# A change to a kernel

A Trainium2 kernel in Tile. Each change is traced through the code before it is run; then its result is given, and at the end why.

## The inputs

From the reference program:

~~~python
D_MODEL = 2048
BATCH = 1
SEQ = 128
DEPTH = 1
DEC_BATCH = 1
DEC_SEQ = 256
PAST_LEN = 128
GRID_W = 64
D_MIX = D_MODEL
D_HY = D_MIX // 2
HY_ORDER = 2
HY_SHORT = 3
HY_BANDS = 16
HY_EMB_DIM = 1 + 2 * HY_BANDS
HY_FILTER_HIDDEN = 64
HY_SIN_FREQ = 1.0
HY_WINDOW_SHIFT = 0.05
HY_DECAY_MIN = 3.07
HY_DECAY_MAX = 15.35
D_GDN = D_MIX - D_HY
GDN_HEADS = 8
GDN_DK = D_GDN // GDN_HEADS
GDN_DV = D_GDN // GDN_HEADS
GDN_SHORT = 3
GDN_CHUNK = 64
W_IN_COLS = 3 * D_HY + 4 * D_GDN + 4 * GDN_HEADS
D_FF = 5632
N_MOD = 9
RMS_EPS = 1e-6
POS_BASE = 10000.0
kernel_name = 'hyena_gdn_macaron_prefix_flow_step'
~~~

The reference program's inputs, by name, type and shape:

~~~text
x_prompt: float32 [1, 128, 2048]
x_sample: float32 [1, 256, 2048]
state_gdn: float32 [1, 1, 2, 8, 128, 128]
c: float32 [1, 2048]
c_ctx: float32 [2048]
ada_w: float32 [1, 2048, 18432]
ada_b: float32 [1, 18432]
norm_pre: float32 [1, 3, 2048]
norm_post: float32 [1, 3, 2048]
ffn_wg: float32 [1, 2, 2048, 5632]
ffn_wu: float32 [1, 2, 2048, 5632]
ffn_wd: float32 [1, 2, 5632, 2048]
w_in: float32 [1, 2048, 7200]
w_out: float32 [1, 2048, 2048]
hy_conv_w: float32 [1, 3, 3072]
hy_f_w1: float32 [1, 33, 64]
hy_f_b1: float32 [1, 64]
hy_f_w2: float32 [1, 64, 64]
hy_f_b2: float32 [1, 64]
hy_f_w3: float32 [1, 64, 4096]
hy_decay: float32 [1, 2, 1024]
hy_bias: float32 [1, 2, 1024]
hy_out_norm: float32 [1, 1024]
gdn_conv_w: float32 [1, 3, 3072]
gdn_a_log: float32 [1, 2, 8]
gdn_dt_bias: float32 [1, 2, 8]
gdn_o_norm: float32 [1, 128]
~~~

## The kernel

This version passes the check below. Parts that the changes do not touch are left out, as marked.

~~~python
import math
from contextlib import ExitStack
import numpy as np
import concourse.bass as bass
import concourse.tile as tile
from concourse import mybir
F32 = mybir.dt.float32
F32R = mybir.dt.float32r
BF16 = mybir.dt.bfloat16
AF = mybir.ActivationFunctionType
ALU = mybir.AluOpType
PSUM = bass.MemoryType.PSUM
DRAM = bass.MemoryType.DRAM
P = 128
D = 2048
KT = D // P
NP_ = 128
NS = 256
T = NP_ + NS
FF = 5632
NBLK = FF // 512
NMOD = 9
DH = 1024
HEADS = 8
EPS = 1e-6
GRID_W = 64
BANDS = 16
HID = 64
PE_ROWS = (0, 2, 3, 5, 7, 8, 10, 12, 13, 15)
LEVELS = (2, 4, 8, 16, 32, 64)
SEG = ((0, NP_), (NP_, T))
_IN = ["x_prompt", "x_sample", "state_gdn", "c", "c_ctx", "ada_w", "ada_b", "norm_pre", "norm_post",
# ... lines 33 to 35 left out
_OUT = [(1, NP_, D), (1, NS, D), (1, 1, 2, HEADS, 128, 128)]
def constants():
    f4 = np.float32
# ... lines 39 to 42 left out
    col = np.tile(np.arange(GRID_W, dtype=f4), rows)
# ... lines 44 to 51 left out
    ident = np.eye(P)
# ... lines 53 to 58 left out
    lv = np.zeros((P, len(LEVELS), 2, P))
    for a, s in enumerate(LEVELS):
        blk, half = i // (2 * s), (i // s) % 2
        for d in range(2):
            lv[:, a, d, :] = (blk[:, None] == blk[None, :]) & (half[:, None] == 1 - d) & (half[None, :] == d)
    one = np.zeros((P, 2, P))
    one[:, 0, :] = -1.0 * ((i[:, None] % 2 == 0) & (i[None, :] == i[:, None] + 1))
    one[:, 1, :] = -1.0 * ((i[:, None] % 2 == 1) & (i[None, :] == i[:, None] - 1))
    c["tri"] = np.concatenate([tri_f, tri_b, strict_f, strict_b], axis=1).astype(f4)
    c["lv"] = np.concatenate([one.reshape(P, -1), lv.reshape(P, -1)], axis=1).astype(f4)
    def dft(n):
        t = np.arange(n)
        f = np.arange(n)
        ang = 2.0 * math.pi * ((t[:, None] * f[None, :]) % (2 * n)) / (2 * n)
        alt = (-1.0) ** t
        im = -np.sin(ang)
        im[:, 0] = alt
        fwd = np.concatenate([np.cos(ang), im], axis=1)
        gr = np.cos(ang.T) / n
        gr[0] *= 0.5
        gi = -np.sin(ang.T) / n
        gi[0] = alt / (2 * n)
        return fwd, np.concatenate([gr, gi], axis=0)
# ... lines 82 to 86 left out
    feats, tt = [], []
# ... lines 88 to 97 left out
class Builder:
    def __init__(self, ctx, tc, ins, outs, dbg=None):
        self.ctx, self.tc, self.nc = ctx, tc, tc.nc
        self.I, self.O = ins, outs
        self.dbg = dbg or {}
        self.side, self.rate, self.credit = None, 0.0, 0.0
    def pool(self, stack, name, bufs=1, **kw):
        return stack.enter_context(self.tc.tile_pool(name=name, bufs=bufs, **kw))
    def dump(self, name, ap):
        if name in self.dbg:
            self.nc.sync.dma_start(out=self.dbg[name], in_=ap)
    def aux(self, name="aux"):
        return self.psa.tile([P, 512], F32, tag="aux", name=name)
    def acc(self):
        return self.psm.tile([P, T], F32, tag="mm", name="mm")
    def split(self, hi, lo, src):
        self.nc.scalar.copy(out=hi, in_=src)
        self.nc.vector.tensor_tensor(out=lo, in0=src, in1=hi, op=ALU.subtract)
    def unit(self, src, cols=256):
# ... lines 117 to 122 left out
        raw = self.wp.tile([P, 4, 256], F32, tag="raw", name="raw", bufs=3)
        self.nc.sync.dma_start(out=raw[:, :nk, :cols], in_=src.rearrange("(k p) n -> p k n", p=P))
        hi = self.wp.tile([P, 4, 256], F32R, tag="hi", name="hi", bufs=3)
        lo = self.wp.tile([P, 4, 256], F32R, tag="lo", name="lo", bufs=3)
        self.split(hi[:, :nk, :cols], lo[:, :nk, :cols], raw[:, :nk, :cols])
        return hi, lo
    def mm3(self, out, w, k, c, xh, xl, first, last):
        hi, lo = w
        t = self.nc.tensor
        t.matmul(out, hi[:, k, c], xh, start=first, stop=False)
        t.matmul(out, hi[:, k, c], xl, start=False, stop=False)
        t.matmul(out, lo[:, k, c], xh, start=False, stop=last)
    def proj(self, mats, xh, xl, order=(0, 1, 2, 3)):
        mats = [(m + (256,))[:3] for m in mats]
        res = [[self.acc() for _ in range(max(1, m[2] // P))] for m in mats]
        for a, kg in enumerate(order):
            us = [self.unit(w[kg * 512:kg * 512 + 512, c0:c0 + n], n) for w, c0, n in mats]
            for k in range(4):
                kk = kg * 4 + k
                for pts, u, m in zip(res, us, mats):
                    for n, pt in enumerate(pts):
                        wd = min(P, m[2])
                        self.mm3(pt[:wd], u, k, slice(n * P, n * P + wd), xh[:, kk], xl[:, kk],
                                 a == 0 and k == 0, a == len(order) - 1 and k == 3)
        return res
    def setup(self):
        nc, I = self.nc, self.I
        cst = self.cst
        base = cst.tile([P, 256], F32, name="base")
        nc.sync.dma_start(out=base, in_=I["base"])
        self.ident, self.ones = base[:, 0:P], base[:, P:2 * P]
        small = cst.tile([P, 4], F32, name="small")
# ... lines 155 to 158 left out
        self.sel = cst.tile([P, 4], F32, name="sel")
        self.pick = cst.tile([P, 2, 32], F32, name="pick")
# ... lines 161 to 166 left out
        mh = cst.tile([P, 16], F32, name="mh")
        nc.vector.memset(mh, -0.5)
        self.mhalf = mh
# ... lines 170 to 181 left out
        vec = cst.tile([P, tot], F32, name="vec")
        self.vec = {}
        o = 0
        with ExitStack() as st:
            rp = self.pool(st, "rows")
            rt = rp.tile([P, ng, P], F32, name="rt")
# ... lines 188 to 201 left out
        cs = cst.tile([P, KT, 32], F32, name="cs")
# ... lines 203 to 206 left out
        self.modT = cst.tile([P, NMOD, 2, KT], F32, name="modT")
        nc.vector.tensor_scalar(out=self.vec["gconv"], in0=self.vec["gconv"], scalar1=0.5, scalar2=None, op0=ALU.mult)
        nc.vector.tensor_scalar(out=self.vec["onorm"], in0=self.vec["onorm"], scalar1=0.5, scalar2=None, op0=ALU.mult)
    def load_x(self, x):
        nc, I = self.nc, self.I
        rows = NS // GRID_W
        with ExitStack() as st:
            pl = self.pool(st, "xl")
            po = pl.tile([P, 8 * (rows + GRID_W)], F32, tag="po", name="po")
# ... lines 216 to 218 left out
            for t in range(3):
                for hf in range(2):
                    c = slice(hf * DH, hf * DH + DH)
                    xt = pl.tile([P, DH], F32, tag="xt", name="xt", bufs=2)
# ... lines 223 to 239 left out
    def ada(self, m, pool, pe=(), acc=None):
# ... lines 241 to 244 left out
        if pe:
            pa = self.psm.tile([P, 512], F32, tag="mm", name="ada")
        if acc is not None:
            acc, extra = acc[:, :2], acc[:, 2]
        else:
            acc = pool.tile([P, 2, D], F32, tag="acc", name="acc", bufs=1)
        for kt in range(KT):
            for hf in range(2):
                if pe and (2 * kt + hf) % 6 < 2:
                    aw = extra[:, hf * DH:hf * DH + DH]
                else:
                    aw = pool.tile([P, DH], F32, tag="aw", name="aw", bufs=4 if pe else 2)
# ... lines 257 to 279 left out
        sb = pool.tile([P, 512], F32, tag="asb", name="asb", bufs=1)
        nc.scalar.copy(out=sb, in_=pa)
        pt = self.aux()
# ... lines 283 to 290 left out
    def drain_side(self):
        while self.side is not None:
            if next(self.side, self) is self:
                self.side = None
    def rms(self, pool, get, n, const, dim_tag):
        nc = self.nc
        ps = self.aux("sums")
        for i in range(n):
            sq = pool.tile([P, T], F32, tag="sq", name="sq", bufs=5)
# ... lines 300 to 302 left out
        sb = pool.tile([P, T], F32, tag="sq", name="ssb", bufs=5)
        nc.vector.tensor_copy(out=sb, in_=ps[:, :T])
        pt = self.aux("tok")
        for t in range(3):
            nc.tensor.matmul(pt[:, t:t + 1], sb[:, t * P:t * P + P], const, start=True, stop=True)
        r = pool.tile([P, 4], F32, tag="r4", name="r4", bufs=2)
# ... lines 309 to 311 left out
    def coef(self, pool, i):
        ab = pool.tile([P, 2, KT], F32, tag="ab", name="ab", bufs=2)
        g = self.vec["pre"][:, i * KT:i * KT + KT]
        for v in range(2):
            self.nc.vector.scalar_tensor_tensor(out=ab[:, v], in0=self.modT[:, 3 * i + 1, v], scalar=1.0, in1=g,
                                                op0=ALU.add, op1=ALU.mult)
        return ab
    def modulate(self, pool, i, k, ab, x, rb, hh, hl):
        nc = self.nc
        h = pool.tile([P, T], F32, tag="h", name="h", bufs=3)
        nc.vector.tensor_tensor(out=h, in0=x[:, k], in1=rb[:, :T], op=ALU.mult)
        for v, (a, b) in enumerate(SEG):
            nc.scalar.activation(out=h[:, a:b], in_=h[:, a:b], func=AF.Identity,
                                 bias=self.modT[:, 3 * i, v, k:k + 1], scale=ab[:, v, k:k + 1])
        self.split(hh[:, k], hl[:, k], h)
    def operands(self):
        return (self.big.tile([P, KT, T], F32R, tag="b24", name="hh"),
                self.big.tile([P, KT, T], F32R, tag="b24", name="hl"))
    def prenorm(self, pool, x, i):
        rb = self.rms(pool, lambda k: x[:, k], KT, self.c_d, "d")
        ab = self.coef(pool, i)
        hh, hl = self.operands()
        for k in range(KT):
            self.modulate(pool, i, k, ab, x, rb, hh, hl)
        return hh, hl
    def fold_start(self, pool, x, i, half, last=False):
        nc = self.nc
        pg = pool.tile([P, 2, KT], F32, tag="pg", name="pg", bufs=1)
# ... lines 340 to 344 left out
        if not last:
            for k in range(KT):
                sq = pool.tile([P, T], F32, tag="sq", name="sq", bufs=5)
                nc.scalar.activation(out=sq, in_=x[:, k], func=AF.Square)
                self.add_sum(3, k, sq)
    def add_sum(self, q, k, sq):
        self.nc.tensor.matmul(self.f["ps"][32 * q:32 * q + 32, :T], self.ones[:, :32], sq, start=k == 0, stop=k == KT - 1)
    def fold(self, k, y):
        nc, f = self.nc, self.f
        sq = f["pool"].tile([P, T], F32, tag="sq", name="sq", bufs=5)
# ... lines 355 to 360 left out
        xy = f["pool"].tile([P, T], F32, tag="sq", name="xy", bufs=5)
        nc.gpsimd.tensor_tensor(out=xy, in0=y, in1=f["x"][:, k], op=ALU.mult)
        sy = f["pool"].tile([P, T], F32, tag="sq", name="sy", bufs=5)
        nc.scalar.activation(out=sy, in_=y, func=AF.Square)
        return sums + [(1, k, xy), (2, k, sy)]
    def spread(self, r):
        rb = self.aux("rb")
        for t in range(3):
            self.nc.tensor.matmul(rb[:, t * P:t * P + P], r[:, t:t + 1].to_broadcast([P, P]), self.ident, start=True, stop=True)
        return rb
    def fold_end(self):
        nc, f = self.nc, self.f
        tt, ts, st = nc.vector.tensor_tensor, nc.vector.tensor_scalar, nc.vector.scalar_tensor_tensor
        n = 32 if f["last"] else P
        sb = f["pool"].tile([P, T], F32, tag="sq", name="ssb", bufs=5)
        nc.vector.tensor_copy(out=sb[:n], in_=f["ps"][:n, :T])
        pt = self.aux("tok")
# ... lines 378 to 380 left out
        r = f["pool"].tile([P, 3, 3], F32, tag="r3", name="r3", bufs=1)
        r1, r2, s = r[:, 0], r[:, 1], r[:, 2]
        ts(out=s, in0=m[:, :, 0], scalar1=EPS, scalar2=None, op0=ALU.add)
# ... lines 384 to 386 left out
        tt(out=s, in0=m[:, :, 2], in1=r1, op=ALU.mult)
        st(out=s, in0=m[:, :, 1], scalar=2.0, in1=s, op0=ALU.mult, op1=ALU.add)
        tt(out=s, in0=s, in1=r1, op=ALU.mult)
        st(out=s, in0=s, scalar=EPS, in1=m[:, :, 3], op0=ALU.add, op1=ALU.add)
        nc.gpsimd.tensor_tensor(out=r2, in0=s, in1=self.mhalf[:, :3], op=ALU.pow)
        return r1, r2
    def bridge(self, pool, x, y, i):
        nc = self.nc
        ab = self.coef(pool, i)
        r1, r2 = self.fold_end()
        b1, b2 = self.spread(r1), self.spread(r2)
        hh, hl = self.operands()
        for k in range(KT):
            w = pool.tile([P, T], F32, tag="h", name="w", bufs=3)
            nc.vector.tensor_tensor(out=w, in0=y[:, k], in1=b1[:, :T], op=ALU.mult)
            nc.gpsimd.tensor_tensor(out=x[:, k], in0=x[:, k], in1=w, op=ALU.add)
            self.modulate(pool, i, k, ab, x, b2, hh, hl)
        return hh, hl
    def ffn(self, l, x, hh, hl, last=False):
        nc = self.nc
        wg, wu, wd = (self.I[n][0, l] for n in ("ffn_wg", "ffn_wu", "ffn_wd"))
        yacc = self.big.tile([P, KT, T], F32, tag="b24", name="yacc")
        def up_gate(j):
            gh = self.gp.tile([P, 4, T], F32R, tag="gh", name="gh", bufs=2)
            gl = self.gp.tile([P, 4, T], F32R, tag="gl", name="gl", bufs=2)
            for pp in range(2):
# ... lines 413 to 418 left out
                for n in range(2):
                    i = pp * 2 + n
                    sg = self.gp.tile([P, T], F32, tag="sg", name="sg", bufs=2)
                    nc.scalar.activation(out=sg, in_=pg[n], func=AF.Silu)
                    gt = self.gp.tile([P, T], F32, tag="gt", name="gt", bufs=2)
# ... lines 424 to 461 left out
    def emit_start(self, x):
        nc = self.nc
        self.xt = self.big.tile([P, 3, D], F32, tag="b24", name="xt")
        self.yt = self.big.tile([P, 3, D], F32, tag="b24", name="yt")
        for k in range(KT):
            self.by_token(self.xt, k, x[:, k])
    def by_token(self, dst, k, src):
        pt = self.aux()
        for t in range(3):
            self.nc.tensor.transpose(pt[:, t * P:t * P + P], src[:, t * P:t * P + P], self.ident)
        self.nc.scalar.copy(out=dst[:, :, k * P:k * P + P], in_=pt[:, :T].rearrange("p (t f) -> p t f", t=3))
    def emit(self, k, y):
        self.by_token(self.yt, k, y)
    def emit_end(self):
        nc = self.nc
        r1, _ = self.fold_end()
        for t in range(3):
            dst = self.O[0][0] if t == 0 else self.O[1][0, (t - 1) * P:t * P]
            for hf in range(2):
                c = slice(hf * DH, hf * DH + DH)
                nc.vector.scalar_tensor_tensor(out=self.xt[:, t, c], in0=self.yt[:, t, c], scalar=r1[:, t:t + 1],
                                               in1=self.xt[:, t, c], op0=ALU.mult, op1=ALU.add)
                nc.sync.dma_start(out=dst[:, c], in_=self.xt[:, t, c])
    def sine(self, pool, out, x, bias):
        nc = self.nc
        n = x.shape[0]
        a = pool.tile([P, T], F32, tag="sin", name="sa", bufs=2)
        k = pool.tile([P, T], F32, tag="sin", name="sk", bufs=2)
# ... lines 490 to 502 left out
    def filters(self, pool):
        nc, I = self.nc, self.I
        cst = self.cst
        fe = pool.tile([P, T], F32, tag="sin", name="fe", bufs=2)
        nc.sync.dma_start(out=fe[:1 + 2 * BANDS], in_=I["feats"])
        wm = pool.tile([HID, 2 * HID + 2], F32, tag="wm", name="wm")
# ... lines 509 to 512 left out
        tn = pool.tile([P, 3], F32, tag="tn", name="tn")
        nc.sync.dma_start(out=tn, in_=I["tneg"])
        fwd = pool.tile([P, 10 * P], F32, tag="fwd", name="fwd")
        nc.sync.dma_start(out=fwd, in_=I["fwd"])
        fp, fs = fwd[:, :2 * P], fwd[:, 2 * P:].rearrange("p (k f) -> p k f", k=2)
        w3 = self.big.tile([P, 6 * DH], F32, tag="b24", name="w3")
# ... lines 519 to 522 left out
        h1 = pool.tile([HID, T], F32, tag="h1", name="h1")
        h2 = pool.tile([HID, T], F32, tag="h2", name="h2")
# ... lines 525 to 530 left out
        self.nrm = cst.tile([P, 2, 2, 8], F32, name="nrm")
        self.ny = self.dram.tile([2, 2, DH], F32, name="ny")
        self.spec = self.dram.tile([2, 4, P, 3, 2, 256], F32, name="spec")
        hsd2 = self.big.tile([P, 2, 2, 3, 512], F32, tag="b24", name="hsd")
        for o in range(2):
            pn = self.psm.tile([P, 512], F32, tag="mm", name="pn")
            for half in range(2):
                cs = slice(half * 512, half * 512 + 512)
                hsd = hsd2[:, half]
                ab = pool.tile([P, 3, 512], F32, tag="fab", name="fab", bufs=1)
                for t in range(3):
                    win = pool.tile([P, 512], F32, tag="win", name="win", bufs=2)
                    nc.scalar.activation(out=win, in_=dec[:, o, cs], func=AF.Exp, scale=tn[:, t:t + 1])
                    hf = []
                    for d in range(2):
# ... lines 546 to 548 left out
                        h = pool.tile([P, 512], F32, tag=f"fh{d}", name="fh", bufs=1)
# ... lines 550 to 565 left out
                for slot in range(3):
                    ev = pool.tile([P, 2, 512], F32, tag="fev", name="fev", bufs=2)
# ... lines 568 to 581 left out
                for gi, ks in enumerate(((0,), (1, 2))):
# ... lines 583 to 586 left out
                    er = pool.tile([1, 512], F32, tag="er", name="er", bufs=1)
# ... lines 588 to 590 left out
    def conv3(self, u, pt, w):
        nc = self.nc
        nc.scalar.activation(out=u, in_=pt, func=AF.Identity, scale=w(1))
        for a, b in SEG:
            nc.vector.scalar_tensor_tensor(out=u[:, a + 1:b], in0=pt[:, a:b - 1], scalar=w(0), in1=u[:, a + 1:b],
                                           op0=ALU.mult, op1=ALU.add)
            nc.vector.scalar_tensor_tensor(out=u[:, a:b - 1], in0=pt[:, a + 1:b], scalar=w(2), in1=u[:, a:b - 1],
                                           op0=ALU.mult, op1=ALU.add)
    def gates(self, pl, pt):
        nc, I = self.nc, self.I
        sb = pl.tile([32, T], F32, tag="gsb", name="gsb")
# ... lines 602 to 606 left out
        prm = pl.tile([P, 2, 2, HEADS], F32, tag="gprm", name="gprm")
# ... lines 608 to 610 left out
        mk = lambda nm: pl.tile([P, 2, 3, HEADS], F32, tag=nm, name=nm)
        x, e, s, s2, g, beta = (mk(n) for n in ("gx", "ge", "gs", "gs2", "gg", "gbeta"))
        tt, ts, st = nc.vector.tensor_tensor, nc.vector.tensor_scalar, nc.vector.scalar_tensor_tensor
# ... lines 614 to 617 left out
        ts(out=beta, in0=beta, scalar1=1.0, scalar2=None, op0=ALU.add)
        nc.vector.reciprocal(out=beta, in_=beta)
        nc.scalar.activation(out=e, in_=x, func=AF.Abs)
        ts(out=e, in0=e, scalar1=80.0, scalar2=None, op0=ALU.min)
        nc.scalar.activation(out=e, in_=e, func=AF.Exp, scale=-1.0)
        ts(out=s, in0=e, scalar1=2.0, scalar2=None, op0=ALU.add)
        nc.vector.reciprocal(out=s, in_=s)
        tt(out=s, in0=s, in1=e, op=ALU.mult)
        tt(out=s2, in0=s, in1=s, op=ALU.mult)
        ts(out=e, in0=s2, scalar1=2.0 / 17.0, scalar2=2.0 / 15.0, op0=ALU.mult, op1=ALU.add)
# ... lines 628 to 630 left out
        tt(out=e, in0=e, in1=s, op=ALU.mult)
        st(out=g, in0=x, scalar=0.0, in1=e, op0=ALU.max, op1=ALU.add)
# ... lines 633 to 644 left out
        tt(out=flat(ekd), in0=pc[:, 48:96], in1=flat(cp), op=ALU.subtract)
        nc.scalar.activation(out=flat(egc), in_=pc[:, 0:48], func=AF.Exp)
        nc.scalar.activation(out=flat(egl), in_=pc[:, 48:96], func=AF.Exp)
        nc.scalar.activation(out=ekd, in_=ekd, func=AF.Exp)
        negc = mk("negc")
        ts(out=negc, in0=egc, scalar1=-1.0, scalar2=None, op0=ALU.mult)
        self.gd = dict(g=g, beta=beta, egc=egc, egl=egl, ekd=ekd, negc=negc)
    def gdn_pair(self, pl, p, hh, hl, ymix):
        nc, I = self.nc, self.I
        tt, ts, st = nc.vector.tensor_tensor, nc.vector.tensor_scalar, nc.vector.scalar_tensor_tensor
        mm = nc.tensor.matmul
        win = I["w_in"][0]
        gcv = self.vec["gconv"]
        if p == 0:
            self.gbuf = self.big.tile([P, 2, 8, T], F32, tag="b24", name="gbuf")
        gb = self.gbuf[:, p % 2]
        qkv = gb[:, 0:4].rearrange("p (i h) t -> p i h t", i=2)
        ktok = gb[:, 4:6].rearrange("p a (b k) -> p (a b) k", k=P).rearrange("p (t h) k -> p t h k", t=3)
        vtok = gb[:, 6:8].rearrange("p a (b k) -> p (a b) k", k=P).rearrange("p (t h) k -> p t h k", t=3)
        vT = pl.tile([P, 2, T], F32, tag="vT", name="vT", bufs=1)
        for i in range(3):
            pts, = self.proj([(win, 3 * DH + i * DH + p * 256)], hh, hl)
            for n in range(2):
# ... lines 668 to 670 left out
                th = pl.tile([P, T], F32, tag="th", name="th", bufs=2)
# ... lines 672 to 674 left out
        for i in range(2):
            for n in range(2):
                sq = pl.tile([P, T], F32, tag="th", name="gsq", bufs=2)
# ... lines 678 to 686 left out
        nk = pl.tile([P, 2, 3, 2], F32, tag="nk", name="nk", bufs=2)
        rk = pl.tile([P, 2, 3, 2], F32, tag="rk", name="rk", bufs=2)
        fl = lambda a: a.rearrange("p i t h -> p (i t h)")
        ts(out=fl(nk), in0=pn[:, :12], scalar1=EPS, scalar2=None, op0=ALU.add)
        nc.gpsimd.tensor_tensor(out=fl(rk), in0=fl(nk), in1=self.mhalf[:, :12], op=ALU.pow)
        tt(out=nk, in0=nk, in1=rk, op=ALU.mult)
        sqk = nk[:, 1]
        hs = slice(2 * p, 2 * p + 2)
        g = {k: v[:, :, :, hs] for k, v in self.gd.items()}
        sc = pl.tile([P, 3, 2, 3, 2], F32, tag="sc", name="sc", bufs=2)
        cj, bk, kd_s = sc[:, 0], sc[:, 1], sc[:, 2]
# ... lines 698 to 701 left out
        for i, dst in ((1, ktok), (2, vtok)):
            for n in range(2):
                pt = self.aux()
                for t in range(3):
                    nc.tensor.transpose(pt[:, t * P:t * P + P], (qkv[:, 1, n] if i == 1 else vT[:, n])[:, t * P:t * P + P],
                                        self.ident)
                src = pt[:, :T].rearrange("p (t k) -> p t k", t=3)
                if i == 1:
                    nc.scalar.copy(out=dst[:, :, n], in_=src)
                else:
                    tt(out=dst[:, :, n], in0=src, in1=sqk[:, :, n:n + 1].to_broadcast([P, 3, P]), op=ALU.mult)
        dts, att = [], []
        for t in range(3):
            tok = slice(t * P, t * P + P)
            dt, at_ = self.gdn_inverse(pl, t, tok, qkv, g, cj, rk)
            dts.append(dt)
            att.append(at_)
        def vnew(t_of, rhs):
            pv = self.aux("pv")
            for d in range(2):
                for h in range(2):
                    u = d * 2 + h
                    mm(pv[:, u * P:u * P + P], dts[t_of(d)][:, u], rhs(d, h), start=True, stop=True)
            vn = pl.tile([P, 4, P], F32, tag="vn", name="vn", bufs=2)
            for d in range(2):
                tt(out=vn[:, 2 * d:2 * d + 2], in0=pv[:, d * 256:d * 256 + 256].rearrange("p (h v) -> p h v", h=2),
                   in1=bk[:, d, t_of(d)].unsqueeze(2).to_broadcast([P, 2, P]), op=ALU.mult)
            return vn
        def state(t_of, vn, old):
            kd = pl.tile([P, 4, P], F32, tag="kd", name="kd", bufs=1)
            for d in range(2):
                tt(out=kd[:, 2 * d:2 * d + 2], in0=ktok[:, t_of(d)],
                   in1=kd_s[:, d, t_of(d)].unsqueeze(2).to_broadcast([P, 2, P]), op=ALU.mult)
            pS = self.aux("pS")
            for u in range(4):
                mm(pS[:, u * P:u * P + P], kd[:, u], vn[:, u], start=True, stop=True)
            S = pl.tile([P, 4, P], F32, tag="S", name="S", bufs=2)
            if old is None:
                nc.scalar.copy(out=S, in_=pS.rearrange("p (u v) -> p u v", u=4))
            else:
                for d in range(2):
                    for h in range(2):
                        u = d * 2 + h
                        st(out=S[:, u], in0=old[:, u], scalar=g["egl"][:, d, t_of(d), h:h + 1], in1=pS[:, u * P:u * P + P],
                           op0=ALU.mult, op1=ALU.add)
            return S
        osum = pl.tile([P, 3, 2, P], F32, tag="osum", name="osum", bufs=1)
# ... lines 749 to 751 left out
        for h in range(2):
            for d in range(2):
                mm(po[:, h * P:h * P + P], att[0][:, d * 2 + h], vn[:, d * 2 + h], start=d == 0, stop=d == 1)
        nc.scalar.copy(out=osum[:, 0], in_=po[:, :256].rearrange("p (h v) -> p h v", h=2))
        S = state(z0, vn, None)
        for d in range(2):
            nc.sync.dma_start(out=self.O[2][0, 0, d, hs].rearrange("h k v -> k h v"), in_=S[:, 2 * d:2 * d + 2])
        S = pl.tile([P, 4, P], F32, tag="S", name="S", bufs=2)
        for d in range(2):
            nc.sync.dma_start(out=S[:, 2 * d:2 * d + 2], in_=I["state_gdn"][0, 0, d, hs].rearrange("h k v -> k h v"))
        for step in range(2):
            t_of = lambda d: 1 + (step if d == 0 else 1 - step)
            pk, pq = self.aux("pk"), self.aux("pq")
            for d in range(2):
# ... lines 766 to 770 left out
            v2 = pl.tile([P, 4, P], F32, tag="kd", name="v2", bufs=1)
            qs = pl.tile([P, 4, P], F32, tag="qs", name="qs", bufs=1)
# ... lines 773 to 783 left out
            for d in range(2):
                os_ = osum[:, t_of(d)]
                pod = po[:, d * 256:d * 256 + 256].rearrange("p (h v) -> p h v", h=2)
                if step == 0:
                    tt(out=os_, in0=pod, in1=qs[:, 2 * d:2 * d + 2], op=ALU.add)
                else:
                    tt(out=qs[:, 2 * d:2 * d + 2], in0=pod, in1=qs[:, 2 * d:2 * d + 2], op=ALU.add)
                    tt(out=os_, in0=os_, in1=qs[:, 2 * d:2 * d + 2], op=ALU.add)
            if step == 0:
                S = state(t_of, vn, S)
        ss = pl.tile([P, 3, 3, 2], F32, tag="ss", name="ss", bufs=2)
        rq, ssum, fac = ss[:, 0], ss[:, 1], ss[:, 2]
        ts(out=rq, in0=rk[:, 0], scalar1=P ** -0.5, scalar2=None, op0=ALU.mult)
        for t in range(3):
            for h in range(2):
                junk = pl.tile([P, P], F32, tag="junk", name="junk", bufs=1)
                nc.scalar.activation(out=junk, in_=osum[:, t, h], func=AF.Square, accum_out=ssum[:, t, h:h + 1])
        tt(out=fac, in0=rq, in1=rq, op=ALU.mult)
        tt(out=fac, in0=fac, in1=ssum, op=ALU.mult)
        ts(out=fac, in0=fac, scalar1=1.0 / P, scalar2=EPS, op0=ALU.mult, op1=ALU.add)
        f6 = lambda a: a.rearrange("p t h -> p (t h)")
        nc.gpsimd.tensor_tensor(out=f6(fac), in0=f6(fac), in1=self.mhalf[:, :6], op=ALU.pow)
        tt(out=fac, in0=fac, in1=rq, op=ALU.mult)
        tt(out=osum, in0=osum, in1=fac.unsqueeze(3).to_broadcast([P, 3, 2, P]), op=ALU.mult)
        for h in range(2):
            pt = self.aux()
            for t in range(3):
                nc.tensor.transpose(pt[:, t * P:t * P + P], osum[:, t, h], self.ident)
            nc.scalar.activation(out=ymix[:, 8 + 2 * p + h], in_=pt[:, :T], func=AF.Identity, scale=self.vec["onorm"])
    def gdn_gate(self, pl, p, hh, hl, ymix):
        nc = self.nc
        z, = self.proj([(self.I["w_in"][0], 6 * DH + p * 256)], hh, hl)
        for n in range(2):
            zs = pl.tile([P, T], F32, tag="th", name="zs", bufs=2)
            nc.scalar.activation(out=zs, in_=z[n], func=AF.Tanh, scale=0.5)
            nc.vector.scalar_tensor_tensor(out=zs, in0=zs, scalar=1.0, in1=z[n], op0=ALU.add, op1=ALU.mult)
            y = ymix[:, 8 + 2 * p + n]
            nc.vector.tensor_tensor(out=y, in0=y, in1=zs, op=ALU.mult)
    def gdn_inverse(self, pl, t, tok, qkv, g, cj, rk):
        nc = self.nc
        mm = nc.tensor.matmul
        tt, ts, st = nc.vector.tensor_tensor, nc.vector.tensor_scalar, nc.vector.scalar_tensor_tensor
        pe = self.aux("pe")
        gm = pl.tile([P, 4, P], F32, tag="gm", name="gm", bufs=1)
        for d in range(2):
            for h in range(2):
                u = d * 2 + h
                ts(out=gm[:, u], in0=self.strict[d], scalar1=g["g"][:, d, t, h:h + 1], scalar2=None, op0=ALU.mult)
                mm(pe[:, u * P:u * P + P], gm[:, u], self.tri[d], start=True, stop=True)
        et = pl.tile([P, 4, P], F32, tag="et", name="et", bufs=1)
        nc.scalar.activation(out=et, in_=pe.rearrange("p (u i) -> p u i", u=4), func=AF.Exp)
        for d in range(2):
            sgn = 1 if d == 0 else -1
            nc.gpsimd.affine_select(out=et[:, 2 * d:2 * d + 2], in_=et[:, 2 * d:2 * d + 2], pattern=[[0, 2], [sgn, P]],
                                    compare_op=ALU.is_ge, fill=0.0, base=0, channel_multiplier=-sgn)
        pg = self.aux("pg")
        for h in range(2):
            mm(pg[:, h * 256:h * 256 + 256], qkv[:, 1, h, tok], qkv[:, 0:2, h, tok], start=True, stop=True)
        at = pl.tile([P, 4, P], F32, tag="at", name="at", bufs=2)
        att = pl.tile([P, 4, P], F32, tag="att", name="att", bufs=4)
        for d in range(2):
            for h in range(2):
                u = d * 2 + h
                st(out=at[:, u], in0=pg[:, h * 256 + P:h * 256 + 256], scalar=cj[:, d, t, h:h + 1], in1=et[:, u],
                   op0=ALU.mult, op1=ALU.mult)
                st(out=att[:, u], in0=pg[:, h * 256:h * 256 + P], scalar=rk[:, 1, t, h:h + 1], in1=et[:, u],
                   op0=ALU.mult, op1=ALU.mult)
        dt = pl.tile([P, 4, P], F32, tag="dt", name="dt", bufs=4)
        dm = pl.tile([P, 4, P], F32, tag="dm", name="dm", bufs=2)
        for d in range(2):
            us = slice(2 * d, 2 * d + 2)
            tt(out=dt[:, us], in0=at[:, us], in1=self.one[:, d:d + 1].to_broadcast([P, 2, P]), op=ALU.mult)
        tt(out=dt, in0=dt, in1=self.ident.unsqueeze(1).to_broadcast([P, 4, P]), op=ALU.add)
        pb = self.aux("pb")
        p3 = pb.rearrange("p (u i) -> p u i", u=4)
        def flip(dst, src):
            for u in range(4):
                nc.tensor.transpose(p3[:, u], src[:, u], self.ident)
            nc.scalar.copy(out=dst, in_=p3)
        flip(dm, dt)
        for a, s in enumerate(LEVELS):
            for u in range(4):
                mm(p3[:, u], at[:, u], dm[:, u], start=True, stop=True)
            zc = pl.tile([P, 4, P], F32, tag="zc", name="zc", bufs=2)
            tt(out=zc.rearrange("p (d h) i -> p d h i", d=2), in0=p3.rearrange("p (d h) i -> p d h i", d=2),
               in1=self.lv[:, a].unsqueeze(2).to_broadcast([P, 2, 2, P]), op=ALU.mult)
            if a + 1 < len(LEVELS):
                for u in range(4):
                    mm(p3[:, u], dt[:, u], zc[:, u], start=True, stop=True)
                tt(out=dm, in0=dm, in1=p3, op=ALU.subtract)
                flip(dt, dm)
            else:
                for u in range(4):
                    mm(p3[:, u], zc[:, u], dt[:, u], start=True, stop=True)
                tt(out=dt, in0=dt, in1=p3, op=ALU.subtract)
        return dt, att
    def long_conv(self, pl, u, o, q):
        nc = self.nc
        mm = nc.tensor.matmul
        tt, st = nc.vector.tensor_tensor, nc.vector.scalar_tensor_tensor
        sp = pl.tile([P, 3, 2, 256], F32, tag="sp", name="sp", bufs=1)
        nc.sync.dma_start(out=sp, in_=self.spec[o, q])
        ny = pl.tile([1, 2, 256], F32, tag="ny", name="ny", bufs=2)
        nc.sync.dma_start(out=ny, in_=self.ny[o:o + 1, :, q * 256:q * 256 + 256])
        tok = pl.tile([P, 3, 256], F32, tag="tok", name="tok", bufs=2)
# ... lines 889 to 908 left out
        w = pl.tile([P, 3, 256], F32, tag="w", name="w", bufs=1)
        for slot in range(3):
# ... lines 911 to 913 left out
            w2 = pl.tile([P, 256], F32, tag="w2", name="w2", bufs=2)
# ... lines 915 to 920 left out
        for d in range(2):
# ... lines 922 to 924 left out
            for e in range(2):
                mm(py[:, 0:P], yf[:, 2, e, ds_], self.gp_[:, e], start=e == 0, stop=e == 1)
            for n, (e, f) in enumerate(((0, 0), (0, 1), (1, 0), (1, 1))):
                mm(py[:, P:T], yf[:, f, e, ds_], self.gs[:, e * 2 + f], start=n == 0, stop=n == 3)
            nc.scalar.activation(out=u[:, d], in_=u[:, d], func=AF.Identity, scale=hb[:, o * 8 + c:o * 8 + c + 1])
            for v, (a, b) in enumerate(SEG):
                st(out=u[:, d, a:b], in0=py[:, a:b], scalar=self.nrm[:, o, v, c:c + 1], in1=u[:, d, a:b],
                   op0=ALU.mult, op1=ALU.add)
    def hyena(self, pl, gt, hh, hl, ymix):
        nc = self.nc
        win = self.I["w_in"][0]
        hcv = self.vec["hconv"]
        cv = pl.tile([P, 20 * P], F32, tag="cv", name="cv")
        nc.sync.dma_start(out=cv[:, :10 * P], in_=self.I["fwd"])
        nc.sync.dma_start(out=cv[:, 10 * P:], in_=self.I["inv"])
        self.fp, self.fs = cv[:, :2 * P], cv[:, 2 * P:10 * P].rearrange("p (k f) -> p k f", k=2)
        self.gp_ = cv[:, 10 * P:12 * P].rearrange("p (e t) -> p e t", e=2)
        self.gs = cv[:, 12 * P:].rearrange("p (f t) -> p f t", f=4)
        self.hbuf = self.big.tile([P, 2, 2, 3, 2, 256], F32, tag="b24", name="hbuf")
        self.turn = 0
        cur = {}
        def part(i, q, pts=None):
            if pts is None:
                pts, = self.proj([(win, i * DH + q * 256)], hh, hl)
            u = pl.tile([P, 2, T], F32, tag=f"hx{min(i, 1)}", name="hx", bufs=3)
            for n in range(2):
                c = i * 8 + q * 2 + n
                self.conv3(u[:, n], pts[n], lambda j: hcv[:, j * 24 + c:j * 24 + c + 1])
                if i:
                    out = u[:, n] if i == 1 else ymix[:, q * 2 + n]
                    nc.vector.tensor_tensor(out=out, in0=u[:, n], in1=cur[q][:, n], op=ALU.mult)
            if i < 2:
                self.long_conv(pl, u, i, q)
                cur[q] = u
        ab, v0, v1 = self.proj([(win, 7 * DH, 32), (win, 0), (win, 256)], hh, hl)
        part(0, 0, v0)
        part(0, 1, v1)
        self.gates(gt, ab[0])
        for i, q in ((1, 0), (0, 2), (1, 1), (2, 0), (0, 3), (1, 2), (2, 1), (1, 3), (2, 2), (2, 3)):
            part(i, q)
        rb = self.rms(pl, lambda k: ymix[:, k], 8, self.c_dh, "dh")
        hn = self.vec["hnorm"]
        for k in range(8):
            nc.vector.scalar_tensor_tensor(out=ymix[:, k], in0=ymix[:, k], scalar=hn[:, k:k + 1], in1=rb[:, :T],
                                           op0=ALU.mult, op1=ALU.mult)
    def run(self):
        nc, tc, ctx, I = self.nc, self.tc, self.ctx, self.I
        self.cst = self.pool(ctx, "cst")
        self.wp = self.pool(ctx, "wp")
        self.dram = self.pool(ctx, "dram", space=DRAM)
        self.big = self.pool(ctx, "big", bufs=4)
        x = self.big.tile([P, KT, T], F32, tag="b24", name="x")
        xd = self.dram.tile([P, KT, T], F32, name="xd")
        y = None
        gst = ExitStack()
        with ExitStack() as st:
            self.psm = self.pool(st, "psm0", bufs=5, space=PSUM)
            self.psa = self.pool(st, "psa0", bufs=3, space=PSUM)
            with ExitStack() as s2:
# ... lines 984 to 989 left out
                with ExitStack():
                    acc = self.big.tile([P, 3, D], F32, tag="b24", name="acc0")
# ... lines 992 to 997 left out
            with ExitStack() as s2:
                self.gp = self.pool(s2, "ffn1")
                ap = self.pool(s2, "ada1")
                def rest():
                    for m in range(2, NMOD - 1):
                        yield from self.ada(m, ap)
                hh, hl = self.prenorm(self.gp, x, 0)
                self.dump("hh", hh)
                self.side, self.rate, self.credit = rest(), 32.0 * 6 / 250.0, 0.0
                y = self.ffn(0, x, hh, hl)
                self.rate = 0.0
                self.dump("y1", y)
                hh, hl = self.bridge(self.gp, x, y, 1)
                self.dump("x1", x)
                nc.sync.dma_start(out=xd, in_=x)
            gt = self.pool(gst, "gtab")
            tab = gt.tile([P, 4 * P], F32, name="tab")
            nc.sync.dma_start(out=tab, in_=I["tri"])
            self.tri = [tab[:, 0:P], tab[:, P:2 * P]]
            self.strict = [tab[:, 2 * P:3 * P], tab[:, 3 * P:4 * P]]
            nl = len(LEVELS) + 1
            lv = gt.tile([P, nl, 2, P], BF16, name="lv")
            with ExitStack() as s2:
                lf = self.pool(s2, "lf").tile([P, nl, 2, P], F32, name="lf")
                nc.sync.dma_start(out=lf, in_=I["lv"].rearrange("p (a d c) -> p a d c", a=nl, d=2))
                nc.gpsimd.tensor_copy(out=lv, in_=lf)
            self.one, self.lv = lv[:, 0], lv[:, 1:]
            ymix = self.big.tile([P, KT, T], F32, tag="b24", name="ymix")
            with ExitStack() as s2:
                self.hyena(self.pool(s2, "hy"), gt, hh, hl, ymix)
            self.dump("yhy", ymix[:, :8])
        with ExitStack() as st:
            self.psm = self.pool(st, "psm2", bufs=4, space=PSUM)
            self.psa = self.pool(st, "psa2", bufs=4, space=PSUM)
            with ExitStack() as s2:
                s2.enter_context(gst)
                pl = self.pool(s2, "gdn")
                for p in range(HEADS // 2):
                    self.gdn_pair(pl, p, hh, hl, ymix)
                for p in range(HEADS // 2):
                    self.gdn_gate(pl, p, hh, hl, ymix)
                self.dump("ymix", ymix)
                yh = self.big.tile([P, KT, T], F32R, tag="b24", name="yh")
                yl = self.big.tile([P, KT, T], F32R, tag="b24", name="yl")
                for k in range(KT):
                    self.split(yh[:, k], yl[:, k], ymix[:, k])
                first = self.proj([(I["w_out"][0], 0)], yh, yl)
            self.gp = self.pool(st, "ffn2")
            yo = self.big.tile([P, KT, T], F32, tag="b24", name="yo")
            x = self.big.tile([P, KT, T], F32, tag="b24", name="x")
            nc.sync.dma_start(out=x, in_=xd)
            self.fold_start(self.gp, x, 1, 1.0)
            for pr in range(8):
# ... lines 1051 to 1062 left out
def program(tc, ins, outs, dbg=None):
    with ExitStack() as ctx:
        Builder(ctx, tc, ins, outs, dbg).run()
def kernel(**inputs):
# ... lines 1067 to 1072 left out
    for name, a in given.items():
        a = np.ascontiguousarray(a)
        arrays[f"in_{name}_dram"] = a
        ins[name] = nc.dram_tensor(f"in_{name}_dram", a.shape, mybir.dt.from_np(a.dtype), kind="ExternalInput").ap()
    for i, shape in enumerate(_OUT):
        outs.append(nc.dram_tensor(f"out_{i}_dram", shape, F32, kind="ExternalOutput").ap())
# ... lines 1079 to 1083 left out
~~~

## The check

Each version is built for the chip and then run in the instruction-level simulator with its race detector on. The run must end, and the outputs must be finite and agree with the reference within bounds. A version can fail by a data race, a semaphore race, a deadlock, NaN or inf, wrong values, a read of memory that it has not written, or a refusal by the build. The simulator fills memory that was never written with NaN and refuses most reads of bytes that still belong to an earlier tile. Tile gives a tile its slot at its first write; tiles of one tag take their slots in the order in which the code first writes them, while other ready work may be reordered; a deadlock over slots is found when the kernel is built.

## Change 1, to the kernel above

~~~diff
--- before.py
+++ after.py
@@ -1,5 +1,7 @@
+import itertools
 import math
 from contextlib import ExitStack
+import ml_dtypes
 import numpy as np
 import concourse.bass as bass
 import concourse.tile as tile
@@ -65,7 +67,7 @@
     one[:, 0, :] = -1.0 * ((i[:, None] % 2 == 0) & (i[None, :] == i[:, None] + 1))
     one[:, 1, :] = -1.0 * ((i[:, None] % 2 == 1) & (i[None, :] == i[:, None] - 1))
     c["tri"] = np.concatenate([tri_f, tri_b, strict_f, strict_b], axis=1).astype(f4)
-    c["lv"] = np.concatenate([one.reshape(P, -1), lv.reshape(P, -1)], axis=1).astype(f4)
+    c["lv"] = np.concatenate([one.reshape(P, -1), lv.reshape(P, -1)], axis=1).astype(ml_dtypes.bfloat16)
     def dft(n):
         t = np.arange(n)
         f = np.arange(n)
@@ -649,7 +651,7 @@
         negc = mk("negc")
         ts(out=negc, in0=egc, scalar1=-1.0, scalar2=None, op0=ALU.mult)
         self.gd = dict(g=g, beta=beta, egc=egc, egl=egl, ekd=ekd, negc=negc)
-    def gdn_pair(self, pl, p, hh, hl, ymix):
+    def gdn_pair(self, pl, p, hh, hl):
         nc, I = self.nc, self.I
         tt, ts, st = nc.vector.tensor_tensor, nc.vector.tensor_scalar, nc.vector.scalar_tensor_tensor
         mm = nc.tensor.matmul
@@ -710,6 +712,13 @@
                     nc.scalar.copy(out=dst[:, :, n], in_=src)
                 else:
                     tt(out=dst[:, :, n], in0=src, in1=sqk[:, :, n:n + 1].to_broadcast([P, 3, P]), op=ALU.mult)
+        return dict(p=p, qkv=qkv, ktok=ktok, vtok=vtok, g=g, cj=cj, bk=bk, kd_s=kd_s, rk=rk, hs=hs)
+    def gdn_scan(self, pl, c, ymix):
+        nc, I = self.nc, self.I
+        tt, ts, st = nc.vector.tensor_tensor, nc.vector.tensor_scalar, nc.vector.scalar_tensor_tensor
+        mm = nc.tensor.matmul
+        p, qkv, ktok, vtok, g, cj, bk, kd_s, rk, hs = (
+            c[k] for k in ("p", "qkv", "ktok", "vtok", "g", "cj", "bk", "kd_s", "rk", "hs"))
         dts, att = [], []
         for t in range(3):
             tok = slice(t * P, t * P + P)
@@ -755,10 +764,10 @@
         nc.scalar.copy(out=osum[:, 0], in_=po[:, :256].rearrange("p (h v) -> p h v", h=2))
         S = state(z0, vn, None)
         for d in range(2):
-            nc.sync.dma_start(out=self.O[2][0, 0, d, hs].rearrange("h k v -> k h v"), in_=S[:, 2 * d:2 * d + 2])
+            nc.gpsimd.dma_start(out=self.O[2][0, 0, d, hs].rearrange("h k v -> k h v"), in_=S[:, 2 * d:2 * d + 2])
         S = pl.tile([P, 4, P], F32, tag="S", name="S", bufs=2)
         for d in range(2):
-            nc.sync.dma_start(out=S[:, 2 * d:2 * d + 2], in_=I["state_gdn"][0, 0, d, hs].rearrange("h k v -> k h v"))
+            nc.gpsimd.dma_start(out=S[:, 2 * d:2 * d + 2], in_=I["state_gdn"][0, 0, d, hs].rearrange("h k v -> k h v"))
         for step in range(2):
             t_of = lambda d: 1 + (step if d == 0 else 1 - step)
             pk, pq = self.aux("pk"), self.aux("pq")
@@ -809,16 +818,15 @@
             pt = self.aux()
             for t in range(3):
                 nc.tensor.transpose(pt[:, t * P:t * P + P], osum[:, t, h], self.ident)
-            nc.scalar.activation(out=ymix[:, 8 + 2 * p + h], in_=pt[:, :T], func=AF.Identity, scale=self.vec["onorm"])
+            y = ymix[:, 2 * p + h]
+            st(out=y, in0=pt[:, :T], scalar=self.vec["onorm"], in1=y, op0=ALU.mult, op1=ALU.mult)
     def gdn_gate(self, pl, p, hh, hl, ymix):
         nc = self.nc
         z, = self.proj([(self.I["w_in"][0], 6 * DH + p * 256)], hh, hl)
         for n in range(2):
             zs = pl.tile([P, T], F32, tag="th", name="zs", bufs=2)
             nc.scalar.activation(out=zs, in_=z[n], func=AF.Tanh, scale=0.5)
-            nc.vector.scalar_tensor_tensor(out=zs, in0=zs, scalar=1.0, in1=z[n], op0=ALU.add, op1=ALU.mult)
-            y = ymix[:, 8 + 2 * p + n]
-            nc.vector.tensor_tensor(out=y, in0=y, in1=zs, op=ALU.mult)
+            nc.vector.scalar_tensor_tensor(out=ymix[:, 2 * p + n], in0=zs, scalar=1.0, in1=z[n], op0=ALU.add, op1=ALU.mult)
     def gdn_inverse(self, pl, t, tok, qkv, g, cj, rk):
         nc = self.nc
         mm = nc.tensor.matmul
@@ -839,8 +847,7 @@
         pg = self.aux("pg")
         for h in range(2):
             mm(pg[:, h * 256:h * 256 + 256], qkv[:, 1, h, tok], qkv[:, 0:2, h, tok], start=True, stop=True)
-        at = pl.tile([P, 4, P], F32, tag="at", name="at", bufs=2)
-        att = pl.tile([P, 4, P], F32, tag="att", name="att", bufs=4)
+        at, att = self.ring["at"](), self.ring["att"]()
         for d in range(2):
             for h in range(2):
                 u = d * 2 + h
@@ -848,8 +855,7 @@
                    op0=ALU.mult, op1=ALU.mult)
                 st(out=att[:, u], in0=pg[:, h * 256:h * 256 + P], scalar=rk[:, 1, t, h:h + 1], in1=et[:, u],
                    op0=ALU.mult, op1=ALU.mult)
-        dt = pl.tile([P, 4, P], F32, tag="dt", name="dt", bufs=4)
-        dm = pl.tile([P, 4, P], F32, tag="dm", name="dm", bufs=2)
+        dt, dm = self.ring["dt"](), self.ring["dm"]()
         for d in range(2):
             us = slice(2 * d, 2 * d + 2)
             tt(out=dt[:, us], in0=at[:, us], in1=self.one[:, d:d + 1].to_broadcast([P, 2, P]), op=ALU.mult)
@@ -864,7 +870,7 @@
         for a, s in enumerate(LEVELS):
             for u in range(4):
                 mm(p3[:, u], at[:, u], dm[:, u], start=True, stop=True)
-            zc = pl.tile([P, 4, P], F32, tag="zc", name="zc", bufs=2)
+            zc = self.ring["zc"]()
             tt(out=zc.rearrange("p (d h) i -> p d h i", d=2), in0=p3.rearrange("p (d h) i -> p d h i", d=2),
                in1=self.lv[:, a].unsqueeze(2).to_broadcast([P, 2, 2, P]), op=ALU.mult)
             if a + 1 < len(LEVELS):
@@ -930,7 +936,7 @@
             for v, (a, b) in enumerate(SEG):
                 st(out=u[:, d, a:b], in0=py[:, a:b], scalar=self.nrm[:, o, v, c:c + 1], in1=u[:, d, a:b],
                    op0=ALU.mult, op1=ALU.add)
-    def hyena(self, pl, gt, hh, hl, ymix):
+    def hyena(self, pl, gt, hh, hl, ymix, x, xd):
         nc = self.nc
         win = self.I["w_in"][0]
         hcv = self.vec["hconv"]
@@ -940,6 +946,8 @@
         self.fp, self.fs = cv[:, :2 * P], cv[:, 2 * P:10 * P].rearrange("p (k f) -> p k f", k=2)
         self.gp_ = cv[:, 10 * P:12 * P].rearrange("p (e t) -> p e t", e=2)
         self.gs = cv[:, 12 * P:].rearrange("p (f t) -> p f t", f=4)
+        for k in range(KT):
+            nc.gpsimd.dma_start(out=xd[:, k], in_=x[:, k])
         self.hbuf = self.big.tile([P, 2, 2, 3, 2, 256], F32, tag="b24", name="hbuf")
         self.turn = 0
         cur = {}
@@ -1009,7 +1017,6 @@
                 self.dump("y1", y)
                 hh, hl = self.bridge(self.gp, x, y, 1)
                 self.dump("x1", x)
-                nc.sync.dma_start(out=xd, in_=x)
             gt = self.pool(gst, "gtab")
             tab = gt.tile([P, 4 * P], F32, name="tab")
             nc.sync.dma_start(out=tab, in_=I["tri"])
@@ -1017,30 +1024,44 @@
             self.strict = [tab[:, 2 * P:3 * P], tab[:, 3 * P:4 * P]]
             nl = len(LEVELS) + 1
             lv = gt.tile([P, nl, 2, P], BF16, name="lv")
-            with ExitStack() as s2:
-                lf = self.pool(s2, "lf").tile([P, nl, 2, P], F32, name="lf")
-                nc.sync.dma_start(out=lf, in_=I["lv"].rearrange("p (a d c) -> p a d c", a=nl, d=2))
-                nc.gpsimd.tensor_copy(out=lv, in_=lf)
+            nc.sync.dma_start(out=lv, in_=I["lv"].rearrange("p (a d c) -> p a d c", a=nl, d=2))
             self.one, self.lv = lv[:, 0], lv[:, 1:]
             ymix = self.big.tile([P, KT, T], F32, tag="b24", name="ymix")
             with ExitStack() as s2:
-                self.hyena(self.pool(s2, "hy"), gt, hh, hl, ymix)
+                self.hyena(self.pool(s2, "hy"), gt, hh, hl, ymix, x, xd)
             self.dump("yhy", ymix[:, :8])
+            yd = self.dram.tile([P, 8, T], F32, name="yd")
+            for k in range(8):
+                nc.gpsimd.dma_start(out=yd[:, k], in_=ymix[:, k])
         with ExitStack() as st:
             self.psm = self.pool(st, "psm2", bufs=4, space=PSUM)
             self.psa = self.pool(st, "psa2", bufs=4, space=PSUM)
             with ExitStack() as s2:
                 s2.enter_context(gst)
                 pl = self.pool(s2, "gdn")
-                for p in range(HEADS // 2):
-                    self.gdn_pair(pl, p, hh, hl, ymix)
-                for p in range(HEADS // 2):
-                    self.gdn_gate(pl, p, hh, hl, ymix)
-                self.dump("ymix", ymix)
+                yg = self.big.tile([P, KT, T], F32, tag="b24", name="yg")
+                more = yg[:, 8:].rearrange("p a (b c) -> p (a b) c", c=P).rearrange("p (n u) c -> p n u c", u=4)
+                self.ring = {}
+                for i, (nm, n, extra) in enumerate((("at", 2, 1), ("dm", 2, 1), ("dt", 4, 2), ("att", 4, 2), ("zc", 3, 0))):
+                    own = pl.tile([P, n, 4, P], F32, tag=nm, name=nm)
+                    o = (0, 1, 2, 4, 6)[i]
+                    self.ring[nm] = itertools.cycle([own[:, j] for j in range(n)] + [more[:, o + j] for j in range(extra)]).__next__
+                npair = HEADS // 2
+                for p in range(npair):
+                    c = self.gdn_pair(pl, p, hh, hl)
+                    if p < npair - 1:
+                        self.gdn_gate(pl, p, hh, hl, yg)
+                    self.gdn_scan(pl, c, yg)
+                    if p == npair - 1:
+                        self.gdn_gate(pl, p, hh, hl, yg)
                 yh = self.big.tile([P, KT, T], F32R, tag="b24", name="yh")
                 yl = self.big.tile([P, KT, T], F32R, tag="b24", name="yl")
-                for k in range(KT):
-                    self.split(yh[:, k], yl[:, k], ymix[:, k])
+                for k in range(8):
+                    y = self.gbuf[:, 0, k]
+                    nc.sync.dma_start(out=y, in_=yd[:, k])
+                    self.split(yh[:, k], yl[:, k], y)
+                for k in range(8):
+                    self.split(yh[:, 8 + k], yl[:, 8 + k], yg[:, k])
                 first = self.proj([(I["w_out"][0], 0)], yh, yl)
             self.gp = self.pool(st, "ffn2")
             yo = self.big.tile([P, KT, T], F32, tag="b24", name="yo")
~~~

### Trace

1. The hunks, in order.
- Imports: `itertools`, `ml_dtypes`.
- `c["lv"]` becomes bf16 on the host.
- `gdn_pair` loses `ymix` and ends after the k/v transposes; the rest becomes `gdn_scan`.
- The DMAs of `S` move from sync to gpsimd.
- The scan's tail becomes `y = pt * onorm * y` on VectorE, with `y = ymix[:, 2 * p + h]`. It now reads `y`.
- `gdn_gate` writes `ymix[:, 2 * p + n]` outright.
- `at`, `att`, `dt`, `dm`, `zc` come from `self.ring`, not from pool tags.
- The store `xd <- x` moves into `hyena`, as 16 gpsimd DMAs.
- `lf` and its cast are removed; `lv` is loaded directly.
- New DRAM tile `yd` takes `ymix[:, :8]`.
- New `b24` tile `yg`: rows 0..7 hold results, rows 8..15 are spare ring entries.
- New call order of pair, gate and scan.
- `yh`/`yl` are split from `gbuf[:, 0, k]` (reloaded from `yd`) and from `yg[:, k]`.

2. `lv`. The values are -1, 0 and 1, exact in bf16. `mybir.dt.from_np(a.dtype)` declares the input from the array, and the tile is `BF16`. Source and destination agree, so the sync queue performs no cast. The Trainium skill (DMA: Bandwidth & Descriptors) ties casting DMAs to GpSimd. Lines 1067 to 1072 of `kernel` are left out and not guessed at. The removed `tensor_copy` was the only writer of `lv`; the DMA is now that writer, and Tile orders the readers after it.

3. GpSimd DMAs. `S`, `x`, `xd`, `ymix` and `yd` are fp32 in SBUF or DRAM, none in PSUM. `xd[:, k]` is written in `hyena`; `nc.sync.dma_start(out=x, in_=xd)` reads it later through a pool tile whose accesses Tile tracks. `yd[:, k]` is written for k = 0..7 after the last `hnorm` scaling and read for the same k. Every byte read from `xd` and `yd` has a writer.

4. `b24` slots, `bufs=4`. Do five tiles ever have to live together?
- In `hyena`: `hh`, `hl` and `x` hold three slots. `hbuf` is first written inside `long_conv` of `part(0, 0)` (lines left out) and takes the fourth. `ymix` is first written in `part(2, 0)` and takes the slot of `x`, whose last readers are the 16 DMAs, which wait on nothing later.
- In the GDN phase: `gbuf` and `yg` take the slots of `hbuf` and `ymix`; `ymix` frees after the `yd` DMAs. Live: `hh`, `hl`, `gbuf`, `yg`.
- `yh` and `yl` take the slots of `hh` and `hl`, last read by the gate projection for p = 3, which the code places earlier.
- `yo` and `x` take the slots of `gbuf` and `yg` after the splits.

Four at most at each point, so no slot cycle forms.

5. The rings. `yg[:, 8:]` holds 8 × 384 = 3072 floats, that is 24 blocks of 128, so `more` has 6 entries of [4, 128]. Offsets (0, 1, 2, 4, 6) with extras (1, 1, 2, 2, 0) give `at` entry 0, `dm` entry 1, `dt` entries 2 and 3, `att` entries 4 and 5, `zc` none. They are disjoint and in range, and apart from rows 0..7.
- Ring lengths: `at` 3, `dm` 3, `dt` 6, `att` 6, `zc` 3.
- `dt` and `att`: three draws per scan, all live together once the three inverses are done. p = 0 takes 0..2, p = 1 takes 3..5, p = 2 takes 0..2, p = 3 takes 3..5. No entry repeats inside a scan.
- `at` and `dm`: one draw per inverse, dead at its return.
- `zc`: six draws per inverse, each read by four matmuls before the next draw.

Each entry is fully written before its first read (`st(out=at[:, u]`, `tt(out=dt[:, us]`, `flip(dm, dt)`), and Tile's access history orders reuse within a tile.

6. Space. Before: `at` 2, `att` 4, `dt` 4, `dm` 2, `zc` 2 slots of 2 KiB, 28 KiB. Now, if each own tile takes one slot (the `gdn` pool's default `bufs=1`): 2 + 2 + 4 + 4 + 3 = 15 units, 30 KiB. Growth is 2 KiB. The total cannot be formed from the printed lines, so a refusal for space stays a small open risk.

7. The new VectorE instruction. `in0=pt[:, :T]` is the one PSUM tensor input; `in1=y` and the pointer scalar `onorm` are in SBUF and start at partition 0. The output is fp32 in SBUF. `onorm` served as a per-partition `scale` before, so its shape is [P, 1]. The operands are legal.

8. Who writes `yg[:, 2p + h]` before the scan's tail reads it as `in1=y`? The writers of rows 0..7 are `gdn_gate` and that tail itself.
- p = 0: `p < npair - 1` holds; the gate writes rows 0 and 1, the scan multiplies them. The result is gate × pt × onorm, as before.
- p = 1: rows 2 and 3, same order. p = 2: rows 4 and 5, same order.
- p = 3: `3 < 3` is false, so the gate is skipped and `gdn_scan` runs first. Its tail reads `yg[:, 6]` and `yg[:, 7]`. The ring entries lie in rows 8..15 and the earlier gates wrote rows 0..5. Nothing has written rows 6 and 7 under the name `yg`.

By step 4 the slot came from `ymix` or `hbuf`. Rows 6 and 7 cover bytes 9216..12287 of each partition. `hyena` wrote those bytes if the slot was that of `ymix` (rows 6 and 7). `hbuf` spans 24576 bytes and was used by `long_conv`. Earlier `b24` tiles of full size also passed through every slot. The bytes therefore still belong to an earlier tile, and the simulator refuses such a read. The gate's write comes later in program order, so Tile orders it after the read and no schedule repairs it.

9. Past that point. The late gate for p = 3 executes `out=ymix[:, 2 * p + n]` with no read of the old value. It overwrites rows 6 and 7 with the gate alone, so heads 6 and 7 lose their scan output, and any NaN from step 8 would be erased. That gives finite wrong values, but only after the read of step 8.

10. Remaining places. `rk`, `nk` and `sc` have `bufs=2` and cross from pair to scan of the same p. The gate's `zs` shares tag `th`, whose earlier tiles are consumed inside `gdn_pair`. `gbuf[:, 0, k]` is overwritten from `yd` after its last readers in the scan for p = 2, ordered within the tile; p = 3 uses `gbuf[:, 1]`. `yh` rows 0..7 come from Hyena and rows 8..15 from `yg[:, 0..7]`, matching the old layout.

11. Weighing. No build refusal is shown; space is an unquantified 2 KiB. The read of `yg[:, 6]` in the scan for p = 3 occurs on every schedule and precedes the overwrite of step 9. The forecast is a refused read of bytes that still hold another tile's data, with wrong values as the fault behind it.

Verdict before the run: it reads memory that it has not written, or goes out of bounds (chance of passing: 2 in 100).

### Result

The version read memory that it had not written, or went out of bounds.

~~~text
RuntimeError: Attempt to read data for sbuf tensor yg_13507 (id: 1637) accessed memory that's potentially conflicting with
  - ymix_11067 (line 1029, 
~~~

## Trying a fix

Step 8 found this fault: the refused read of `yg` is the tail of `gdn_scan` for p = 3, rows 6 and 7, and `ymix` is the slot's earlier owner. The message is cut after line 1029. The guard `if p < npair - 1:` set it off; the gate must come first.

~~~diff
--- before.py
+++ after.py
@@ -1050,9 +1050,6 @@
                 for p in range(npair):
                     c = self.gdn_pair(pl, p, hh, hl)
-                    if p < npair - 1:
-                        self.gdn_gate(pl, p, hh, hl, yg)
+                    self.gdn_gate(pl, p, hh, hl, yg)
                     self.gdn_scan(pl, c, yg)
-                    if p == npair - 1:
-                        self.gdn_gate(pl, p, hh, hl, yg)
                 yh = self.big.tile([P, KT, T], F32R, tag="b24", name="yh")
                 yl = self.big.tile([P, KT, T], F32R, tag="b24", name="yl")
~~~

Each scan now multiplies rows that its own gate has written, and no later gate overwrites rows 6 and 7. The first version reached the simulator, so space is settled; no tile is added. The last pair takes the order that p = 0 to 2 already had, so a new slot cycle is unlikely. What remains is a fault that the stopped run hid, such as a race around the GpSimd DMAs of `xd`, `yd` and `S`. Chance of passing: 85 in 100.

The patched version passed the check.

The pass confirms that the gate's write before the scan's tail removes the refused read, and that no race or deadlock lay behind it under the check; a chip was not tried. It cures the fault: heads 6 and 7 now keep their scan output too. It gives up one part of the change, the place of the last pair's gate after its scan. No other printed place needs mending.

## Why change 1 failed

The deciding rule is the check's: most reads of bytes that still belong to an earlier tile are refused, this VectorE read among them. Before the change nothing unwritten was read: the scan's tail wrote its `ymix` rows outright, and `gdn_gate` multiplied into them afterwards, for every pair.

By the code a chip would be harmed too (not run): the late gate overwrites its rows without reading them, so heads 6 and 7 lose their scan output.

The trace in hindsight. One detail of step 10 is false: `nk` does not cross from pair to scan, since the dict that `gdn_pair` returns holds `rk` and the parts of `sc` but not `nk`; this does not bear on the result. Step 8 decided it, and the message settles its choice between `ymix` and `hbuf`: the slot had been that of `ymix`. The failing run got past the build, which settles the space doubt of step 6 and the slot count of step 4. The pass of the patched version also bears out the `lv` input of step 2, which rested on left-out lines of `kernel`, and the ring entries of step 5. Step 4 took the first write of `hbuf` from left-out lines of `long_conv`. The overwrite of step 9 follows from the code, but no run reached a comparison of values with it in place.

To carry over. When a change swaps which of two stages writes a tile outright and which multiplies into it, check the call order on every loop trip, above all a specially handled last trip. The outright write must precede the read-modify-write for each row.
